# A change to a kernel

A Trainium2 kernel in raw Bass. Each change is traced through the code before it is run; then its result is given, and at the end why.

## The inputs

From the reference program:

~~~python
D_MODEL = 1024
BATCH = 1
SEQ = 512
DEPTH = 1
CHUNK = 64
N_META = 16
Q_BLOCK = 128
HEAD_DIM = 64
H_SB = 8
H_DIFF = 4
D_SB = H_SB * HEAD_DIM
D_DIFF = H_DIFF * 2 * HEAD_DIM
D_MIX = D_SB + D_DIFF
D_IN = 3 * D_SB + 3 * D_DIFF
N_BUCKETS = 32
MAX_DISTANCE = 128
N_EXPERTS = 32
TOP_K = 4
D_FF = D_MODEL
SWIGLU_ALPHA = 1.702
SWIGLU_LIMIT = 7.0
EXPERT_BLOCK = 128
NORM_EPS = 1e-6
SUBLN_EPS = 1e-5
NEG_BIG = -1e30
kernel_name = "hymba_stickbreak_diffattn_gptoss_moe"
_drawn_inputs = setup_inputs
def setup_inputs(seed: int = 0) -> dict:
    key = jax.random.key(seed)
    ks = jax.random.split(key, 20)
    f32 = jnp.float32
    nrm = lambda k, shape, s: jax.random.normal(k, shape, f32) * s
    return {
        "x": nrm(ks[0], (BATCH, SEQ, D_MODEL), 1.0),
        "meta_tokens": nrm(ks[1], (N_META, D_MODEL), 1.0),
        "rel_bias": nrm(ks[2], (N_BUCKETS, H_DIFF), 0.3),
        "attn_norm": 1.0 + nrm(ks[3], (DEPTH, D_MODEL), 0.02),
        "w_in": nrm(ks[4], (DEPTH, D_MODEL, D_IN), D_MODEL ** -0.5),
        "w_out": nrm(ks[5], (DEPTH, D_MIX, D_MODEL), D_MIX ** -0.5),
        "lambda_q1": nrm(ks[6], (DEPTH, HEAD_DIM), 0.1),
        "lambda_k1": nrm(ks[7], (DEPTH, HEAD_DIM), 0.1),
        "lambda_q2": nrm(ks[8], (DEPTH, HEAD_DIM), 0.1),
        "lambda_k2": nrm(ks[9], (DEPTH, HEAD_DIM), 0.1),
        "subln_gain": 1.0 + nrm(ks[10], (DEPTH, 2 * HEAD_DIM), 0.02),
        "ffn_norm": 1.0 + nrm(ks[11], (DEPTH, D_MODEL), 0.02),
        "w_router": nrm(ks[12], (DEPTH, D_MODEL, N_EXPERTS), D_MODEL ** -0.5),
        "b_router": nrm(ks[13], (DEPTH, N_EXPERTS), 0.01),
        "w1": nrm(ks[14], (DEPTH, N_EXPERTS, D_MODEL, 2 * D_FF), D_MODEL ** -0.5),
        "b1": nrm(ks[15], (DEPTH, N_EXPERTS, 2 * D_FF), 0.01),
        "w2": nrm(ks[16], (DEPTH, N_EXPERTS, D_FF, D_MODEL), D_FF ** -0.5),
        "b2": nrm(ks[17], (DEPTH, N_EXPERTS, D_MODEL), 0.01),
        "final_norm": 1.0 + nrm(ks[18], (D_MODEL,), 0.02),
    }
def setup_inputs(seed=0):
    import zlib
    import numpy as np
    out = dict(_drawn_inputs(seed))
    spreads = {}
    factors = {'lambda_k2': 4.229, 'b1': 8.0, 'b2': 8.0, 'final_norm': 2.905}
    for name, (base, spread) in spreads.items():
        noise = np.random.default_rng([zlib.crc32(name.encode()), seed]).standard_normal(out[name].shape)
        drawn = base * np.exp(spread * noise) if base else spread * noise
        out[name] = __import__('jax').numpy.asarray(drawn.astype(out[name].dtype))
    for name, factor in factors.items():
        out[name] = (out[name] * factor).astype(out[name].dtype)
    return out
~~~

## The kernel

This version passes the check below. Parts that the changes do not touch are left out, as marked.

~~~python
import numpy as np
import concourse.bass as bass
from concourse import mybir
from contextlib import ExitStack
F32 = mybir.dt.float32
BF16 = mybir.dt.bfloat16
I32 = mybir.dt.int32
U32 = mybir.dt.uint32
ACT = mybir.ActivationFunctionType
ALU = mybir.AluOpType
AX = mybir.AxisListType
P = 128
D = 1024
KT = D // P
T = 512
TT = T // P
META = 16
NKEY = META + T
HD = 64
HS, HF = 8, 4
NE, TOPK = 32, 4
SLOTS = 32
Q = P // SLOTS
QD = D // Q
# ... lines 25 to 28 left out
CH = 8192
# ... lines 30 to 33 left out
ROUNDS = HS
REL0 = NKEY - 1
NREL = 656
NEG, FAR = -1e30, 3e38
# ... lines 38 to 54 left out
def shape_constants():
# ... lines 56 to 69 left out
    spare = Q * T + np.arange(P)
    a[:, C_D] = np.arange(P) // SLOTS - spare
    a[:, C_B] = spare
    a[:, C_R] = T + np.arange(P) % SLOTS
# ... lines 74 to 87 left out
        self.eng, self.sem, self.n = eng, sem, 0
# ... lines 89 to 92 left out
def build(nc, I, out):
    ctx = ExitStack()
    with ctx:
        def sb(name, shape, dt=F32):
            return ctx.enter_context(nc.sbuf_tensor("sb_" + name, shape, dt))
# ... lines 98 to 105 stand in the diff
        def slot(i):
            return arena[:, i * CH:(i + 1) * CH].rearrange("p (h k n) -> p h k n", h=2, k=KT)
        def w1t(par):
            return arena[:, 3 * par * CH:(3 * par + 2) * CH].rearrange("p (k n) -> p k n", k=KT)
        def w2t(par):
            return arena[:, (3 * par + 2) * CH:(3 * par + 3) * CH].rearrange("p (k n) -> p k n", k=KT)
        stick = arena[:, 0:CH]
# ... lines 113 to 117 left out
        assert o + 14 * P <= CH
        dif = arena[:, CH:2 * CH]
        scb = [dif[:, 2 * i * NKEY:2 * (i + 1) * NKEY].rearrange("p (s n) -> p s n", s=2) for i in range(4)]
        ofs = 8 * NKEY
        aTb = [dif[:, ofs + i * 5 * P:ofs + (i + 1) * 5 * P].rearrange("p (b q) -> p b q", b=5)
               for i in range(2)]
        ofs += 10 * P
        oflat = dif[:, ofs:ofs + HF * TT * P]
        oall = oflat.rearrange("p (u d) -> p u d", d=P)
        ofs += HF * TT * P
        nmd, rsd, rid = (dif[:, ofs + i * 16:ofs + (i + 1) * 16].rearrange("p (b s) -> p b s", b=4)
                         for i in range(3))
# ... lines 130 to 135 stand in the diff
        fsq = arena[:, 5 * D:9 * D].rearrange("p (t d) -> p t d", t=TT)
        fg = arena[:, 9 * D:13 * D].rearrange("p (t d) -> p t d", t=TT)
        wo = slot(2)
        o = 3 * CH
        qs = arena[:, o:o + 4 * T].rearrange("p (f q) -> p f q", f=4)
        o += 4 * T
        qd = arena[:, o:o + 4 * T].rearrange("p (f q) -> p f q", f=4)
# ... lines 143 to 154 stand in the diff
        v = vreg.rearrange("p (t d) -> p t d", t=5)
        o += 5 * D
        bias = arena[:, o:o + HF * NKEY].rearrange("p (h c) -> p h c", h=HF)
        bchunk = arena[0:NE, o:o + D]
        mid = arena[0:NE, o + D:o + D + D // 2].bitcast(BF16)
        o += HF * NKEY
        left = arena[:, o:6 * CH]
        gain = vreg[:, 0:D]
        stage = [vreg[:, D:2 * D], vreg[:, 2 * D:3 * D]]
        stT = [vreg[:, (3 + i) * D:(4 + i) * D].rearrange("p (k n) -> p k n", k=KT) for i in range(2)]
        mx = vreg[0:META, 3 * D:4 * D]
        wr = left[:, 0:KT * NE].rearrange("p (k e) -> p k e", k=KT)
# ... lines 167 to 177 left out
        def turned(o):
            return work[:, o:o + QD].rearrange("p (j n) -> p j n", j=2)
        def pairs(rows, j):
            return rows.rearrange("p (n j) -> p j n", j=2)[:, j, :]
        xg = [work[:, 0:QD], work[:, QD:2 * QD]]
        xT = turned(2 * QD)
        gat = [work[:, 3 * QD:4 * QD], work[:, 4 * QD:5 * QD]]
        actT = turned(5 * QD)
        yb = [work[b * SLOTS:(b + 1) * SLOTS, 6 * QD:10 * QD] for b in range(2)]
# ... lines 187 to 218 left out
        ball = sb("ball", [P, 3 * D], BF16)
# ... lines 220 to 224 left out
        selb = sb("selb", [P, 2, SLOTS], BF16)
# ... lines 226 to 233 left out
        gidx = sb("gidx", [P, 2], I32)
# ... lines 235 to 237 left out
        ss, rs, rinv, ntop = sm[:, 0:5], sm[:, 5:13], sm[:, 13:18], sm[:, 18:19]
        gcol, nlam, lsum, tot = sm[:, 22:23], sm[:, 23:24], sm[:, 24:26], sm[:, 26:27]
        nm, nx, ny, eps6, eps5 = sm[:, 29:33], sm[:, 33:34], sm[:, 34:35], sm[:, 35:36], sm[:, 38:39]
        ones1 = sm[:, 39:40]
        nx5, ny5 = sm[:, 40:45], sm[:, 45:50]
        PS = ctx.enter_context(nc.psum_tensor("PS", [P, 8, 512], F32))
        PF = PS[:, :, :].rearrange("p b n -> p (b n)")
        ca_in, cb_in, gain_in, meta_in = sem("ca_in"), sem("cb_in"), sem("gain_in"), sem("meta_in")
        x_in = [sem(f"x_in{t}") for t in range(TT)]
        w_in_full = [sem(f"w_in_full{g}") for g in range(6)]
        wo_full, hot_in, lam_in, rout_in = sem("wo_full"), sem("hot_in"), sem("lam_in"), sem("rout_in")
        btab_out, bias_in, bch_in = sem("btab_out"), sem("bias_in"), sem("bch_in")
        pool_step, dve_step, act_step = sem("pool_step"), sem("dve_step"), sem("act_step")
        consts_ready, ss_done, xn_done = sem("consts_ready"), sem("ss_done"), sem("xn_done")
        rinv_ready, eps_ready = sem("rinv_ready"), sem("eps_ready")
        tr_done, nT_ready = sem("tr_done"), sem("nT_ready")
# ... lines 254 to 265 stand in the diff
        op_done, h_ready, hsq_done, xf_ready = sem("op_done"), sem("h_ready"), sem("hsq_done"), sem("xf_ready")
        xf_out = [sem(f"xf_out{t}") for t in range(TT)]
        h_out, xfT_done, xfT_ready = sem("h_out"), sem("xfT_done"), sem("xfT_ready")
        lg_done, e4_in, e4_ready, msk_ready = sem("lg_done"), sem("e4_in"), sem("e4_ready"), sem("msk_ready")
        rank_done, nb_ready, bs_done, cmp_ready = sem("rank_done"), sem("nb_ready"), sem("bs_done"), sem("cmp_ready")
# ... lines 271 to 275 left out
        w1_full = [[sem(f"w1_full{par}{c}") for c in range(4)] for par in range(2)]
# ... lines 277 to 279 left out
        xg_in = [sem("xg_in0"), sem("xg_in1")]
# ... lines 281 to 284 left out
        actT_done, actT_ready, y_ready, y_out = sem("actT_done"), sem("actT_ready"), sem("y_ready"), sem("y_out")
        acc_in, fin_sq, fin_ready, out_out = sem("acc_in"), sem("fin_sq"), sem("fin_ready"), sem("out_out")
        fin_gain, fin_root, fin_odd = sem("fin_gain"), sem("fin_root"), sem("fin_odd")
        units = [(g, i) for g in range(3) for i in range(5 if g == 2 else 4)]
        units += [(g, i) for i in range(4) for g in (3, 4, 5)] + [(5, 4)]
        is_q = [g in (0, 3) for g, _ in units]
        EARLY = 8
        banks = [(2 * (u % 4), 2 * (u % 4) + 1) if g == 1 else (2 * (u % 4),)
                 for u, (g, _) in enumerate(units[:EARLY])]
        banks += [(3,), (4,), (5,), (3,), (4,)]
        banks += [(5,), (3, 4), (5,), (3,), (4, 5), (3,)] * 2 + [(4,)]
        PSTEPS = KT * (len(units) - EARLY)
        def evicted(u):
            return sum(is_q[:u + 1]) if is_q[u] else u + 1 - sum(is_q[:u + 1])
        def before_in_banks(u):
            return max((x for x in range(u) if set(banks[x]) & set(banks[u])), default=None)
# ... lines 301 to 306 stand in the diff
            return I["w1"][e, c * QD:(c + 1) * QD, :].rearrange("(p j) n -> p j n", j=2)
        def w2v(e, c):
            return I["w2"][e, 2 * c * QD:2 * (c + 1) * QD, :].rearrange("(c p j) n -> p c j n", c=2, j=2)
        def w2d(par, c):
            return w2t(par)[:, 4 * c:4 * c + 4, :].rearrange("p (c j) n -> p c j n", j=2)
        @block.sync
        def _(sp):
            sp.dma_start(mx, I["meta_tokens"]).then_inc(meta_in, 16)
            sp.dma_start(gain, I["attn_norm"].to_broadcast([P, D])).then_inc(gain_in, 16)
            for t in range(TT):
                sp.dma_start(h[:, t, :], I["x"][t * P:(t + 1) * P, :]).then_inc(x_in[t], 16)
            sp.dma_start(gcol, I["subln_gain"].rearrange("a p -> p a")).then_inc(lam_in, 16)
            for j, n in enumerate(("lambda_q1", "lambda_k1", "lambda_q2", "lambda_k2")):
                sp.dma_start(lamv[:, j, :], I[n].to_broadcast([P, HD])).then_inc(lam_in, 16)
            for g in range(6):
                sp.dma_start(slot(g // 2)[:, g % 2], I["w_in"][:, g * 512:(g + 1) * 512]
                             .rearrange("(k p) n -> p k n", p=P)).then_inc(w_in_full[g], 16)
            sp.wait_ge(brow_ready, 2)
            sp.dma_start(btab.ap(), brow.unsqueeze(1).to_broadcast([HF, P, NREL])).then_inc(btab_out, 16)
            sp.wait_ge(btab_out, 16)
# ... lines 327 to 368 stand in the diff
                for par in range(2):
                    e = sp.value_load(order[0:1, bass.ds(2 * i + par, 1)], min_val=0, max_val=NE - 1)
                    last = sp.value_load(btabi[0:1, bass.ds(2 * i + (par - 2), 1)], min_val=1, max_val=MAXBLK)
                    for c in range(4):
                        sp.wait_ge(w1_read, 4 * last + c)
                        sp.dma_start(w1t(par)[:, 2 * c:2 * c + 2, :],
                                     I["w1"][bass.ds(e, 1), c * QD:(c + 1) * QD, :]
                                     .rearrange("e (p j) n -> p (e j) n", j=2)).then_inc(w1_full[par][c], 16)
                    for c in range(2):
                        sp.wait_ge(w2_read if c == 0 else y_done, last)
                        sp.dma_start(w2d(par, c),
                                     I["w2"][bass.ds(e, 1), 2 * c * QD:2 * (c + 1) * QD, :]
# ... lines 381 to 383 left out
            sp.dma_start(fgain, I["final_norm"].to_broadcast([P, D])).then_inc(acc_in, 16)
            sp.wait_ge(y_out, nb * 16)
            for t in range(TT):
                sp.dma_start(fh[:, t, :], acc[t * P:(t + 1) * P, :]).then_inc(x_in[t], 16)
# ... lines 388 to 392 left out
        def _(pool):
            step = Steps(pool, pool_step)
            pool.dma_start(cstage, I["cb"]).then_inc(cb_in, 16)
            zero = Steps(pool, zeros_ready)
            zero(nc.gpsimd.memset(arena[:, 3 * CH + 8 * T:3 * CH + 8 * T + 2 * ZW], 0.0))
# ... lines 398 to 404 left out
            for c in range(3):
                src = I["b1"][:, c * D:(c + 1) * D] if c < 2 else I["b2"]
                pool.dma_start(bchunk, src).then_inc(bch_in, 16)
                pool.wait_ge(bch_in, 16 * (c + 1))
                cols = slice(c * D, (c + 1) * D)
# ... lines 410 to 418 left out
            nc.gpsimd.memset(bias[0:HD, :, NKEY - HD:NKEY], -NEG).then_inc(masked, 1)
            pool.wait_ge(masked, 1)
            pool.wait_ge(proj_done, EARLY)
            zero(nc.gpsimd.memset(wTm, 0.0))
# ... lines 423 to 455 stand in the diff
            with pool.Fori(0, MAXBLK // 2) as i:
                for b in range(2):
                    g = 2 * i + (1 + b)
                    with pool.If(g < nb):
# ... lines 460 to 462 left out
                        pool.wait_ge(y_out, g * 16)
# ... lines 464 to 466 left out
            pool.wait_ge(xg_in[0], (nb + 5) // 2 * 16)
            pool.wait_ge(xg_in[1], (nb + 4) // 2 * 16)
            pool.wait_ge(y_out, nb * 16)
        @block.scalar
        def _(act):
            step = Steps(act, act_step)
            def rsqrt(src, y, n, eps):
                rows = slice(0, src.shape[0])
                step(nc.scalar.activation(y, src, ACT.Ln, scale=1.0 / n, bias=eps[rows]))
                act.activation(y, y, ACT.Exp, scale=-0.5).then_inc(rinv_ready, 1)
            act.preload_act_table_set("natural_log_exp_and_others")
            act.dma_start(ca[:, :], I["ca"]).then_inc(ca_in, 16)
            act.dma_start(ct, I["ct"]).then_inc(ca_in, 16)
            act.dma_start(hot, I["hot"]).then_inc(hot_in, 16)
            act.dma_start(rs[0:NE, 0:HF], I["rel_bias"]).then_inc(hot_in, 16)
            srcs = [mx] + [h[:, t, :] for t in range(TT)]
            def nT_copy(i):
                act.wait_ge(tr_done, i + 1)
                s = 2 * (i % 4)
                rows = META if i == 0 else P
                c0 = 0 if i == 0 else META + (i - 1) * P
                act.activation(nT[:, :, c0:c0 + rows].rearrange("p (b k) n -> p b k n", b=2),
                               PS[:, s:s + 2, :].rearrange("p b (k n) -> p b k n", k=4)[:, :, :, 0:rows],
                               ACT.Copy).then_inc(nT_ready, 1)
            act.wait_ge(eps_ready, 3)
            for i in range(5):
                rows = META if i == 0 else P
                act.wait_ge(meta_in if i == 0 else x_in[i - 1], 16)
                if i == 4:
                    act.wait_ge(ss_done, 1)
                act.activation(PS[0:rows, 2 * (i % 4):2 * (i % 4) + 2, :],
                               srcs[i].rearrange("p (b n) -> p b n", b=2), ACT.Square,
                               accum_out=ss[0:rows, i:i + 1]).then_inc(ss_done, 1)
# ... lines 500 to 503 left out
            def query_copies(u0, u1):
                for u in range(u0, u1):
# ... lines 506 to 508 left out
                    act.wait_ge(proj_done, u + 1)
                    if g == 0:
                        act.activation(qs[:, f, :], PS[:, banks[u][0], :], ACT.Copy).then_inc(q_ready, 1)
# ... lines 512 to 522 left out
            def stick_stay(r):
                act.wait_ge(z_done, 2 * r + 2)
                if r >= 1:
                    act.wait_ge(scan_done, r)
# ... lines 527 to 537 left out
            for r in range(ROUNDS):
# ... lines 539 to 544 left out
                act.activation(wTx[:, 0:4, :], turned(5 * r), ACT.Copy).then_inc(wa_ready, 1)
# ... lines 546 to 550 left out
                act.activation(wTx[:, 4:6, :], turned(5 * r + 1)[:, 0:2, :], ACT.Copy).then_inc(wa_ready, 1)
                upto = EARLY + place_of(r, 3) // KT
# ... lines 553 to 557 left out
                act.activation(wTm[0:META, :, :], turned(5 * r + 3)[0:META, :, :], ACT.Copy).then_inc(wa_ready, 1)
                act.wait_ge(pv_done, r + 1)
                low, high = sorted(HALVES[r % 2])
                act.activation(qs[:, r // 2, :].rearrange("p (t q) -> p t q", q=P)[:, low:high + 1:high - low, :],
                               turned(5 * r + 4)[:, 0:2, :], ACT.Copy).then_inc(stick_ready, 1)
            query_copies(done, len(units))
            def diff_exp(i):
                w = META + P * (i % TT + 1)
                act.wait_ge(sc_ready, 2 * i + 2)
                for s in range(2):
                    sc = scb[i % 4][:, s, 0:w]
                    act.activation(sc, sc, ACT.Exp, scale=-1.0, bias=nmd[:, i % 4, s:s + 1],
                                   accum_out=rsd[:, i % 4, s:s + 1]).then_inc(p_ready, 1)
            def diff_copies(i):
                t = i % TT
                act.wait_ge(aT_done, i + 1)
                act.activation(aTb[i % 2][:, 0:t + 1, :],
                               PS[:, 4, 0:(t + 1) * P].rearrange("p (b q) -> p b q", q=P),
                               ACT.Copy).then_inc(aTx_ready, 1)
            def diff_squares(i):
                act.wait_ge(o_kept, i + 1)
                if i >= 1:
# ... lines 580 to 585 stand in the diff
                diff_copies(i)
                if i + 3 < HF * TT:
                    diff_exp(i + 3)
                diff_squares(i)
            act.wait_ge(osq_done, HF * TT)
            rsqrt(ssd, rinvd, 2 * HD, eps5)
            def token_norm(t):
                act.wait_ge(h_ready, 2 * (t + 1))
# ... lines 594 to 600 stand in the diff
            for t in range(TT):
                if t == 0:
                    token_norm(0)
                act.wait_ge(xfT_done, t + 1)
                if t >= 2:
                    act.wait_ge(lg_done, t - 1)
                act.activation(stT[t % 2].rearrange("p (b k) n -> p b k n", b=2),
                               PS[:, 4:6, :].rearrange("p b (k n) -> p b k n", k=4),
                               ACT.Copy).then_inc(xfT_ready, 1)
# ... lines 610 to 612 left out
                act.activation(e4, v8[:, 0:TOPK], ACT.Exp, bias=ntop[:, 0:1], accum_out=tot)\
                    .then_inc(e4_ready, 1)
            def xT_copy(n, b):
                act.wait_ge(xT_done, n + 1)
                act.activation(xT, PS[:, 7, 0:QD].rearrange("p (j n) -> p j n", j=2), ACT.Copy)\
                    .then_inc(xT_ready, 1)
            def sigmoid(n, b):
                act.wait_ge(gat_ready, n + 1)
                act.activation(PS[:, 2 + b, 0:QD], gat[b], ACT.Sigmoid, scale=HID_ALPHA).then_inc(sig_ready, 1)
# ... lines 622 to 626 left out
            with act.Fori(0, (MAXBLK + 1) // 2) as i:
                for b in range(2):
                    g = 2 * i + b
                    with act.If(g < nb):
                        act.preload_act_table(ACT.Sigmoid)
                        act.wait_ge(actT_done, g + 1)
                        act.activation(actT, PS[:, 6, 0:QD].rearrange("p (j n) -> p j n", j=2), ACT.Copy)\
# ... lines 634 to 640 left out
            for u in (0, 2):
                for t in (u, u + 1):
                    act.wait_ge(x_in[t], 48)
                    act.activation(fsq[:, t, :], fh[:, t, :], ACT.Square, accum_out=ss[:, t:t + 1]).then_inc(fin_sq, 1)
# ... lines 645 to 651 left out
        def _(dve):
# ... lines 653 to 655 left out
            nc.vector.memset(ss, 1.0).then_inc(eps_ready, 1)
            nc.vector.memset(tot, 1.0).then_inc(w1_read, 3)
            def rsqrt(src, y, n, eps, ready, count):
                rows = slice(0, src.shape[0])
# ... lines 660 to 678 left out
            for i in range(5):
                rows = META if i == 0 else P
# ... lines 681 to 684 left out
                nc.vector.scalar_tensor_tensor(stage[i % 2][0:rows, :], srcs[i], rinv[0:rows, i:i + 1],
                                               gain[0:rows, :], ALU.mult, ALU.mult).then_inc(xn_done, 1)
# ... lines 687 to 690 left out
            dve.wait_ge(lam_in, 80)
# ... lines 692 to 694 left out
            nc.vector.tensor_scalar(gcol, gcol, 1.0 - LAMBDA_INIT, None, ALU.mult).then_inc(lam_exp, 1)
            def kept_copies(u0, u1):
                for u in range(u0, u1):
# ... lines 698 to 700 left out
                    dve.wait_ge(proj_done, u + 1)
# ... lines 702 to 708 left out
                    if f == 4:
# ... lines 710 to 713 left out
                        nc.vector.tensor_copy(v[0:META, 4, c0 + 3 * P:c0 + 4 * P],
                                              PS[96:96 + META, b, 0:P]).then_inc(kv_ready, 1)
# ... lines 716 to 724 left out
            def stick_weights(r):
# ... lines 726 to 728 left out
                nc.vector.tensor_tensor_scan(pref[:, 0:ZW][:, ::-1], ub[:, ::-1], zmask[r % 2][:, ::-1], 1.0,
                                             ALU.mult, ALU.max).then_inc(scan_done, 1)
                dve.wait_ge(scan_done, r + 1)
# ... lines 732 to 736 left out
            for r in range(ROUNDS):
                upto = EARLY + place_of(r, 0) // KT
                kept_copies(done, upto)
                done = upto
                if r + 1 < ROUNDS:
                    stick_weights(r + 1)
                upto = EARLY + place_of(r, 2) // KT
# ... lines 744 to 748 left out
            kept_copies(done, len(units))
            def scores(i):
                hh, t, c = i // TT, i % TT, i % 4
                w = META + P * (t + 1)
                lo = w - P * TT if w > 512 else 0
                dve.wait_ge(sc_done, 2 * i + 2)
                if i == 0:
                    dve.wait_ge(masked, 1)
                if i >= 4:
                    dve.wait_ge(aT_done, i - 3)
# ... lines 759 to 767 stand in the diff
                for s in range(2):
                    nc.vector.tensor_tensor_reduce(
                        scb[c][:, s, lo:w], PS[:, n + s, 0:w - lo], bt[:, lo:w], 1.0,
                        nmd[:, c, 2 + s:3 + s] if lo else FAR,
                        ALU.add, ALU.min, nmd[:, c, s:s + 1]).then_inc(sc_ready, 1)
            def difference(i):
                w = META + P * (i % TT + 1)
# ... lines 775 to 777 left out
                p0, p1 = scb[c][:, 0, 0:w], scb[c][:, 1, 0:w]
                step(nc.vector.tensor_scalar(rid[:, c, 2:3], rid[:, c, 1:2], rsd[:, c, 0:1], nlam,
                                             ALU.mult, ALU.mult))
                nc.vector.scalar_tensor_tensor(p0, p1, rid[:, c, 2:3], p0, ALU.mult, ALU.add)\
                    .then_inc(a_ready, 1)
            def meta_copy(i):
                dve.wait_ge(aT_done, i + 1)
                if i == 0:
                    dve.wait_ge(zeros_ready, 12)
                nc.vector.tensor_copy(aTb[i % 2][0:META, 4, :], PS[0:META, 6 + i % 2, 0:P])\
                    .then_inc(aTm_ready, 1)
            def keep(i):
# ... lines 790 to 795 stand in the diff
            scores(2)
            for i in range(HF * TT):
                if i + 1 < HF * TT:
                    difference(i + 1)
                meta_copy(i)
# ... lines 801 to 806 stand in the diff
                o4 = oall[:, hh * TT:(hh + 1) * TT, :]
# ... lines 808 to 827 stand in the diff
                if t + 1 < TT:
                    token_rows(t + 1)
                dve.wait_ge(lg_done, t + 1)
                if t == 0:
                    dve.wait_ge(rout_in, 32)
                step(nc.vector.tensor_tensor(lg, PS[:, 6, 0:NE], br, ALU.add))
# ... lines 834 to 839 left out
                step(nc.vector.tensor_reduce(gr, oh.rearrange("p k e -> p e k"), AX.X, ALU.add))
# ... lines 841 to 845 left out
                step(nc.vector.tensor_reduce(gd, ohg.rearrange("p k e -> p e k"), AX.X, ALU.add))
# ... lines 847 to 856 left out
            for t in range(TT):
                step(nc.vector.scalar_tensor_tensor(rk[:, t, :], PS[:, 6, 64 + t * NE:64 + (t + 1) * NE], 1.0,
                                                    msk[:, t, :], ALU.add, ALU.mult))
# ... lines 860 to 874 left out
            step(nc.vector.scalar_tensor_tensor(junk, PS[0:NE, 7, 0:NE], code, onesf, ALU.is_lt, ALU.mult,
                                                accum_out=rank))
            step(nc.vector.scalar_tensor_tensor(junk, ie0, rank, ct[0:NE, T_PL:T_PL + NE], ALU.is_equal, ALU.mult,
                                                accum_out=place))
# ... lines 879 to 900 left out
            def selector(n, b):
                nc.vector.tensor_scalar(selb[:, b, :], ca[:, C_EXP:C_EXP + 1].to_broadcast([P, SLOTS]),
                                        egf[:, bass.ds(n, 1)], None, ALU.is_equal).then_inc(sel_ready, 1)
# ... lines 904 to 915 left out
            def slot_rows(n, b, r):
                if not (isinstance(r, int) and r == 0):
                    dve.wait_ge(xg_in[b], r * 16)
# ... lines 919 to 923 left out
                nc.vector.tensor_scalar(c6[:, 7:8], c6[:, 5:6], ca[:, C_D:C_D + 1], ca[:, C_B:C_B + 1],
                                        ALU.mult, ALU.add).then_inc(list_step, 1)
                nc.vector.tensor_scalar(c6[:, 8:9], c6[:, 5:6], ca[:, C_R:C_R + 1], ca[:, C_R:C_R + 1],
                                        ALU.mult, ALU.subtract).then_inc(list_step, 1)
                nc.vector.tensor_scalar(gates[:, bass.ds(n, 1)], c6[:, 0:1], c6[:, 1:2], c6[:, 2:3],
                                        ALU.add, ALU.add).then_inc(list_step, 1)
# ... lines 930 to 934 left out
            def hidden(n, b):
# ... lines 936 to 940 left out
                nc.vector.tensor_tensor(gat[b], gat[b], PS[:, 2 + b, 0:QD], ALU.mult).then_inc(hid_step, 1)
                dve.wait_ge(hid_step, 2 * n + 2)
                nc.vector.scalar_tensor_tensor(gat[b], lin, 1.0, gat[b], ALU.add, ALU.mult).then_inc(act_ready, 1)
            def outputs(n, b):
                dve.wait_ge(y_done, n + 1)
                dve.wait_ge(added, n + 1)
                for c in range(Q):
                    rows = slice(c * SLOTS, (c + 1) * SLOTS)
                    nc.vector.tensor_scalar(yb[b][:, c * QD:(c + 1) * QD], PS[rows, 4, 0:QD],
                                            gates[rows, bass.ds(n, 1)], None, ALU.mult).then_inc(y_ready, 1)
                nc.vector.tensor_copy(sidc[:, b:b + 1], sidx[:, bass.ds(n, 1)]).then_inc(y_ready, 1)
# ... lines 952 to 978 left out
            for u in (0, 2):
                for t in (u, u + 1):
                    dve.wait_ge(x_in[t], 48)
                    nc.vector.tensor_tensor(fg[:, t, :], fh[:, t, :], fgain, ALU.mult).then_inc(fin_gain, 1)
            for u in (0, 2):
# ... lines 984 to 986 left out
                nc.vector.tensor_scalar(nx5[:, 4:5], rinv[:, u:u + 1], 1.0, None, ALU.mult).then_inc(fin_root, 1)
# ... lines 988 to 990 left out
        def _(pe):
            mm = nc.tensor.matmul
            pe.wait_ge(consts_ready, 2)
            for i in range(5):
                rows = META if i == 0 else P
# ... lines 996 to 1002 left out
            pe.wait_ge(hot_in, 32)
# ... lines 1004 to 1008 left out
            def project(k0, k1):
                for i in range(k0, k1):
# ... lines 1011 to 1036 left out
                    if k == KT - 1:
                        last.then_inc(proj_done, 1)
            def stick_scores(r):
# ... lines 1040 to 1043 left out
                def part(s, high, sem=None):
                    rows = slice(s * HD, (s + 1) * HD)
# ... lines 1046 to 1053 left out
                part(0, True).then_inc(zlo_done, 1)
                part(1, False)
                part(0, False).then_inc(z_done, 1)
                pe.wait_ge(zlo_done, r + 1)
                part(1, True).then_inc(z_done, 1)
# ... lines 1059 to 1073 left out
            def turn_second(r):
                if r >= 1:
                    pe.wait_ge(stick_ready, r)
# ... lines 1077 to 1090 left out
            def stick_values(r):
                pe.wait_ge(wd_ready, r + 1)
                pe.wait_ge(wa_ready, 3 * r + 3)
                if r == 0:
                    pe.wait_ge(kv_ready, evicted(units.index((2, 4))))
                f, tiles = r // 2, HALVES[r % 2]
                ring = 6 + (5 * r + 4) % 2
                for i, t in enumerate(tiles):
                    col = P * sorted(tiles).index(t)
                    for b in range(t + 2):
                        for s in range(2):
                            hh = 2 * f + s
# ... lines 1103 to 1110 left out
            pos = KT * EARLY + FIRST_SCORES
# ... lines 1112 to 1114 left out
            for r in range(ROUNDS):
                for j in range(6):
                    to = KT * EARLY + place_of(r, j)
                    project(pos, to)
                    pos = to
                    if j == 0 and r + 1 < ROUNDS:
# ... lines 1121 to 1131 left out
            project(pos, KT * len(units))
            pe.wait_ge(kv_ready, sum(not q for q in is_q))
            pe.wait_ge(q_ready, sum(is_q))
            def diff_scores(i):
                hh, t, b0 = i // TT, i % TT, 2 * (i % 2)
                w = META + P * (t + 1)
                lo = w - P * TT if w > 512 else 0
                if i < 2:
                    pe.wait_ge(sg_ready, 2 * ROUNDS)
                else:
                    pe.wait_ge(sc_ready, 2 * i - 2)
# ... lines 1143 to 1153 stand in the diff
                last.then_inc(sc_done, 1)
            def diff_values(i):
                t = i % TT
                pe.wait_ge(a_ready, i + 1)
                if i < 2:
                    pe.wait_ge(stick_ready, ROUNDS)
                else:
                    pe.wait_ge(o_kept, i - 1)
                a = scb[i % 4][:, 0, :]
                for b in range(t + 1):
                    nc.tensor.transpose(PS[:, 4, b * P:(b + 1) * P],
                                        a[:, META + b * P:META + (b + 1) * P], ident)
                nc.tensor.transpose(PS[0:META, 6 + i % 2, 0:P], a[:, 0:META], ident)\
                    .then_inc(aT_done, 1)
            def diff_product(i):
                hh, t = i // TT, i % TT
                pe.wait_ge(aTx_ready, i + 1)
                pe.wait_ge(aTm_ready, i + 1)
                for j, b in enumerate([*range(t + 1), 4]):
# ... lines 1173 to 1178 stand in the diff
            for i in range(HF * TT):
# ... lines 1180 to 1208 stand in the diff
                    pe.wait_ge(xfT_ready, t)
                for k in range(KT):
                    last = nc.tensor.transpose(PS[:, 4 + k // 4, (k % 4) * P:(k % 4) * P + P],
                                               stage[t % 2][:, k * P:(k + 1) * P], ident)
                last.then_inc(xfT_done, 1)
            def logits(t):
                pe.wait_ge(xfT_ready, t + 1)
                if t == 0:
                    pe.wait_ge(rout_in, 32)
                else:
                    pe.wait_ge(e4_in, t)
                for k in range(KT):
                    last = mm(PS[:, 6, 0:NE], stT[t % 2][:, k, :], wr[:, k, :], start=k == 0, stop=k == KT - 1)
# ... lines 1222 to 1230 left out
            for t in range(TT):
                dst = PS[:, 6, 64 + t * NE:64 + (t + 1) * NE]
                for t2 in range(t):
                    mm(dst, onesb, msk[:, t2, :], start=t2 == 0, stop=False)
                last = mm(dst, strib, msk[:, t, :], start=t == 0, stop=True)
            last.then_inc(rank_done, 1)
            for t in range(TT):
                last = mm(PS[0:NE, 7, 0:1], msk[:, t, :], onesb[:, 0:1], start=t == 0, stop=t == TT - 1)
            last.then_inc(rank_done, 1)
            pe.wait_ge(code_ready, 1)
            mm(PS[0:NE, 7, 0:NE], onesf, keyd, start=True, stop=True).then_inc(codes_done, 1)
            pe.wait_ge(place_ready, 1)
            mm(PS[0:NE, 7, 0:NE], onesf, keyd, start=True, stop=True).then_inc(places_done, 1)
            pe.wait_ge(nb_ready, 1)
            mm(PS[0:NE, 7, 0:2], later, nb2, start=True, stop=True).then_inc(bs_done, 1)
# ... lines 1246 to 1250 left out
            mm(PS[0:1, 4, NE:2 * NE], ee[:, 0:1], at, start=True, stop=True).then_inc(tab_done, 1)
            def turn_x(n, b, r):
                pe.wait_ge(xg_in[b], r * 16 + 16)
# ... lines 1254 to 1269 left out
            def up(g, at_place, par, b):
                w = w1t(par).rearrange("p k (a c n) -> p k a c n", a=2, c=Q)
                for k in range(KT):
                    if k % 2 == 0:
                        pe.wait_ge(w1_full[par][k // 2], (at_place // 2) * 16 + 16)
# ... lines 1275 to 1361 left out
~~~

## The check

Each version is built for the chip and then run in the instruction-level simulator with its race detector on. The run must end, and the outputs must be finite and agree with the reference within bounds. A version can fail by a data race, a semaphore race, a deadlock, NaN or inf, wrong values, a read of memory that it has not written, or a refusal by the build. The simulator fills memory that was never written with NaN and refuses most reads of bytes that still belong to an earlier tile.

## Change 1, to the kernel above

~~~diff
--- before.py
+++ after.py
@@ -98,8 +98,8 @@
         def sem(name):
             return ctx.enter_context(nc.semaphore(name))
         btab = nc.dram_tensor("btab", [HF, P, NREL], F32, kind="Internal")
-        xfd = nc.dram_tensor("xfd", [Q * T, QD], F32, kind="Internal").ap()
-        acc = nc.dram_tensor("accd", [T, D], F32, kind="Internal").ap()
+        xfd = nc.dram_tensor("xfd", [Q * T + P, QD], F32, kind="Internal").ap()
+        acc = nc.dram_tensor("accd", [T + SLOTS, D], F32, kind="Internal").ap()
         def token_tile(table, t):
             return table[Q * P * t:Q * P * (t + 1), :].rearrange("(p c) n -> p (c n)", c=Q)
         arena = sb("arena", [P, 6 * CH])
@@ -130,6 +130,8 @@
         ofs += 48
         ssd, rinvd, nxd, nyd = (dif[:, ofs + i * HF * TT:ofs + (i + 1) * HF * TT] for i in range(4))
         ofs += 4 * HF * TT
+        losc = dif[:, ofs:ofs + 2 * HF * META]
+        ofs += 2 * HF * META
         assert ofs <= CH
         fgain = arena[:, 0:D]
         fh = arena[:, D:5 * D].rearrange("p (t d) -> p t d", t=TT)
@@ -143,12 +145,13 @@
         o += 4 * T
         zmask = [arena[:, o + i * ZW:o + (i + 1) * ZW] for i in range(2)]
         assert o + 2 * ZW <= 4 * CH
+        res = arena[:, 4 * CH - TT * D:4 * CH].rearrange("p (t d) -> p t d", t=TT)
         o = 4 * CH
         h = arena[:, o:o + TT * D].rearrange("p (t d) -> p t d", t=TT)
         kT = arena[:, o:o + KT * NKEY].rearrange("p (f n) -> p f n", f=KT)
         o += KT * NKEY
         nT = arena[:, o:o + KT * NKEY].rearrange("p (k n) -> p k n", k=KT)
-        mixT = arena[:, o:o + KT * T].rearrange("p (k n) -> p k n", k=KT)
+        mixT = arena[:, o:o + HF * T].rearrange("p (k n) -> p k n", k=HF)
         cstage = arena[:, o:o + NCB]
         o += KT * NKEY
         vreg = arena[:, o:o + 5 * D]
@@ -254,12 +257,13 @@
         brow_mm, brow_ready, ball_ready = sem("brow_mm"), sem("brow_ready"), sem("ball_ready")
         zeros_ready, masked = sem("zeros_ready"), sem("masked")
         proj_done, q_ready, kv_ready = sem("proj_done"), sem("q_ready"), sem("kv_ready")
-        z_done, zlo_done, mix_kept = sem("z_done"), sem("zlo_done"), sem("mix_kept")
+        z_done, zlo_done = sem("z_done"), sem("zlo_done")
         u_ready, sg_ready, scan_done, w_ready = sem("u_ready"), sem("sg_ready"), sem("scan_done"), sem("w_ready")
         tp_done, wa_ready, wd_ready = sem("tp_done"), sem("wa_ready"), sem("wd_ready")
         pv_done, stick_ready = sem("pv_done"), sem("stick_ready")
         lam_exp = sem("lam_exp")
-        lo_done = sem("lo_done")
+        lo_done, lo_ready = sem("lo_done"), sem("lo_ready")
+        half_done, half_kept = sem("half_done"), sem("half_kept")
         sc_done, sc_ready, p_ready, a_ready = sem("sc_done"), sem("sc_ready"), sem("p_ready"), sem("a_ready")
         aT_done, aTx_ready, aTm_ready, o_done = sem("aT_done"), sem("aTx_ready"), sem("aTm_ready"), sem("o_done")
         osq_done, o_kept, on_ready, oT_done, diff_ready = sem("osq_done"), sem("o_kept"), sem("on_ready"), sem("oT_done"), sem("diff_ready")
@@ -301,6 +305,7 @@
         def place_of(r, j):
             return min(28 + (5 * (6 * r + j) + 1) // 2, PSTEPS)
         FIRST_SCORES = 20
+        FILL = 2
         MT = (1, 2, 3, 4)
         block = ctx.enter_context(nc.Block())
         def w1v(e, c):
@@ -327,42 +332,49 @@
             sp.wait_ge(ball_ready, 1)
             sp.dma_start(bias, bass.AP(btab, REL0 - META - (T - P), [[NREL - 1, P], [P * NREL, HF], [1, NKEY]]))\
                 .then_inc(bias_in, 16)
-            sp.wait_ge(proj_done, len(units))
-            for n in range(2):
+            def wo_load(n):
                 sp.dma_start(wo[:, n], I["w_out"][:, n * 512:(n + 1) * 512]
                              .rearrange("(k p) n -> p k n", p=P)).then_inc(wo_full, 16)
+            def w1_load(e, c):
+                sp.dma_start(w1t(e)[:, 2 * c:2 * c + 2, :], w1v(e, c)).then_inc(w1_full[e][c], 16)
+            sp.wait_ge(proj_done, len(units))
+            wo_load(0)
+            sp.wait_ge(scan_done, ROUNDS)
+            for t in range(TT):
+                sp.dma_start(res[:, t, :], I["x"][t * P:(t + 1) * P, :]).then_inc(x_in[t], 16)
+            wo_load(1)
             sp.wait_ge(stick_ready, ROUNDS)
             for c in range(2):
-                sp.dma_start(w1t(0)[:, 2 * c:2 * c + 2, :], w1v(0, c)).then_inc(w1_full[0][c], 16)
+                w1_load(0, c)
             sp.dma_start(wr, I["w_router"].rearrange("(k p) e -> p k e", p=P)).then_inc(rout_in, 16)
             sp.dma_start(br, I["b_router"].to_broadcast([P, NE])).then_inc(rout_in, 16)
-            sp.wait_ge(sc_done, 2 * HF * TT)
-            for t in range(TT):
-                sp.dma_start(h[:, t, :], I["x"][t * P:(t + 1) * P, :]).then_inc(x_in[t], 16)
             sp.wait_ge(o_done, HF * TT)
             sp.dma_start(gain, I["ffn_norm"].to_broadcast([P, D])).then_inc(gain_in, 16)
             sp.wait_ge(oT_done, HF)
             for c in range(2, 4):
-                sp.dma_start(w1t(0)[:, 2 * c:2 * c + 2, :], w1v(0, c)).then_inc(w1_full[0][c], 16)
-            sp.wait_ge(mix_kept, 1)
-            for c in range(2):
-                sp.dma_start(w1t(1)[:, 2 * c:2 * c + 2, :], w1v(1, c)).then_inc(w1_full[1][c], 16)
+                w1_load(0, c)
+            sp.wait_ge(half_kept, 2 * TT)
+            sp.wait_ge(sc_done, 2 * HF * TT)
+            w1_load(1, 0)
+            w1_load(1, 2)
             for t in range(TT):
                 sp.wait_ge(h_ready, 2 * (t + 1))
                 sp.dma_start(acc[t * P:(t + 1) * P, :],
-                             h[:, t, :]).then_inc(h_out, 16)
+                             res[:, t, :]).then_inc(h_out, 16)
                 sp.wait_ge(xf_ready, t + 1)
                 sp.dma_start(token_tile(xfd, t),
                              stage[t % 2]).then_inc(xf_out[t], 16)
+            sp.dma_start(acc[T:T + SLOTS, :], res[0:SLOTS, 0, :]).then_inc(h_out, 16)
+            sp.dma_start(xfd[Q * T:Q * T + P, :], stage[1][:, 0:QD]).then_inc(xf_out[TT - 1], 16)
             for c in range(2):
                 sp.dma_start(w2d(0, c), w2v(0, c)).then_inc(w2_full[0][c], 16)
-            sp.wait_ge(h_out, 16 * TT)
+            sp.wait_ge(h_out, 16 * (TT + 1))
             for t in range(TT):
-                sp.wait_ge(xf_out[t], 16)
+                sp.wait_ge(xf_out[t], 32 if t == TT - 1 else 16)
             sp.wait_ge(tab_ready, 1)
             sp.wait_ge(xg_in[0], 16)
-            for c in range(2, 4):
-                sp.dma_start(w1t(1)[:, 2 * c:2 * c + 2, :], w1v(1, c)).then_inc(w1_full[1][c], 16)
+            w1_load(1, 1)
+            w1_load(1, 3)
             for c in range(2):
                 sp.dma_start(w2d(1, c), w2v(1, c)).then_inc(w2_full[1][c], 16)
             with sp.Fori(1, NE // 2) as i:
@@ -423,33 +435,30 @@
             pool.wait_ge(proj_done, len(units))
             for i in range(2):
                 zero(nc.gpsimd.memset(aTb[i][:, 4, :], 0.0))
-            pool.wait_ge(stick_ready, ROUNDS)
-            nc.gpsimd.tensor_copy(mixT[:, 0:4, :], qs).then_inc(mix_kept, 1)
             def gather(n, b):
                 if not (isinstance(n, int) and n == 0):
                     pool.wait_ge(gather_turn, n)
                 pool.wait_ge(list_ready, n + 1)
                 nc.gpsimd.tensor_tensor(sm[:, 36:37], ones1, ones1, ALU.mult).then_inc(gather_turn, 1)
-                pool.indirect_dma_start(out=xg[b], out_offset=None, in_=xfd, bounds_check=Q * T - 1,
-                                        oob_is_err=False, in_offset=bass.IndirectOffsetOnAxis(
-                                            ap=gidx[:, b:b + 1], axis=0)).then_inc(xg_in[b], 16)
+                pool.indirect_dma_start(out=xg[b], out_offset=None, in_=xfd, in_offset=bass.IndirectOffsetOnAxis(
+                    ap=gidx[:, b:b + 1], axis=0)).then_inc(xg_in[b], 16)
             def scatter(n, b):
                 pool.wait_ge(scatter_turn, n + 1)
                 pool.wait_ge(y_ready, 5 * n + 5)
                 nc.gpsimd.tensor_tensor(sm[:, 37:38], ones1, ones1, ALU.mult).then_inc(scatter_turn, 1)
                 pool.indirect_dma_start(out=acc, out_offset=bass.IndirectOffsetOnAxis(
                     ap=sidc[0:SLOTS, b:b + 1], axis=0), in_=yb[b], in_offset=None,
-                    bounds_check=T - 1, oob_is_err=False, compute_op=ALU.add).then_inc(y_out, 16)
+                    compute_op=ALU.add).then_inc(y_out, 16)
             pool.wait_ge(tab_ready, 1)
             nb = pool.value_load(btabi[0:1, NE - 1:NE], min_val=1, max_val=MAXBLK)
             for t in range(TT):
-                pool.wait_ge(xf_out[t], 16)
+                pool.wait_ge(xf_out[t], 32 if t == TT - 1 else 16)
             gather(0, 0)
             gather(1, 1)
             for n in (2, 3, 4):
                 pool.wait_ge(xT_done, n - 1)
                 gather(n, n % 2)
-            pool.wait_ge(h_out, 16 * TT)
+            pool.wait_ge(h_out, 16 * (TT + 1))
             nc.gpsimd.tensor_tensor(sm[:, 37:38], ones1, ones1, ALU.mult).then_inc(scatter_turn, 1)
             nc.gpsimd.tensor_tensor(sm[:, 21:22], ones1, ones1, ALU.mult).then_inc(added, 2)
             scatter(0, 0)
@@ -580,6 +589,8 @@
                     act.wait_ge(osq_done, i)
                 act.activation(osq, oall[:, i, :], ACT.Square,
                                accum_out=ssd[:, i:i + 1]).then_inc(osq_done, 1)
+            act.wait_ge(lo_done, 2)
+            act.activation(losc, PS[:, 5, 0:2 * HF * META], ACT.Copy).then_inc(lo_ready, 1)
             for i in range(3):
                 diff_exp(i)
             for i in range(HF * TT):
@@ -594,7 +605,7 @@
                 if t >= 2:
                     act.wait_ge(xfT_done, t - 1)
                     act.wait_ge(xf_out[t - 2], 16)
-                act.activation(stage[t % 2], h[:, t, :], ACT.Square, accum_out=ss[:, t:t + 1])\
+                act.activation(stage[t % 2], res[:, t, :], ACT.Square, accum_out=ss[:, t:t + 1])\
                     .then_inc(hsq_done, 1)
                 act.wait_ge(hsq_done, t + 1)
                 rsqrt(ss[:, t:t + 1], rinv[:, t:t + 1], D, eps6)
@@ -759,9 +770,12 @@
                 bt = bias[:, hh, NKEY - w:NKEY]
                 n = 2 * (i % 2)
                 if lo:
+                    if hh == 0:
+                        dve.wait_ge(lo_ready, 1)
                     for s in range(2):
                         nc.vector.tensor_tensor_reduce(
-                            scb[c][:, s, 0:lo], PS[:, 5, s * META:(s + 1) * META], bt[:, 0:lo], 1.0, FAR,
+                            scb[c][:, s, 0:lo], losc[:, (s * HF + hh) * META:(s * HF + hh + 1) * META], bt[:, 0:lo],
+                            1.0, FAR,
                             ALU.add, ALU.min, nmd[:, c, 2 + s:3 + s]).then_inc(dve_step, 1)
                         step.n += 1
                     dve.wait_ge(dve_step, step.n)
@@ -790,6 +804,12 @@
                 dve.wait_ge(o_done, i + 1)
                 nc.vector.tensor_scalar(oall[:, i, :], PS[:, 6 + i % 2, 0:P], rid[:, i % 4, 0:1], None, ALU.mult)\
                     .then_inc(o_kept, 1)
+            def half_rows(m):
+                t, n = m % TT, m // TT
+                dve.wait_ge(half_done, m + 1)
+                dve.wait_ge(x_in[t], 32)
+                part = res[:, t, n * 512:(n + 1) * 512]
+                nc.vector.tensor_tensor(part, PS[:, 5, :], part, ALU.add).then_inc(half_kept, 1)
             scores(0)
             scores(1)
             difference(0)
@@ -801,6 +821,8 @@
                 if i + 3 < HF * TT:
                     scores(i + 3)
                 keep(i)
+                if i >= FILL and (i - FILL) % 2 == 1:
+                    half_rows((i - FILL) // 2)
             rsqrt_units(ssd, rinvd, nxd, nyd, 2 * HD, 1e-5, rinv_ready, 2)
             dve.wait_ge(o_kept, HF * TT)
             for hh in range(HF):
@@ -808,20 +830,21 @@
                 nc.vector.tensor_tensor(
                     o4, o4, rinvd[:, hh * TT:(hh + 1) * TT].unsqueeze(2).to_broadcast([P, TT, P]),
                     ALU.mult).then_inc(on_ready, 1)
+            half_rows(2 * TT - 1)
+            dve.wait_ge(half_kept, 2 * TT)
             for hh in range(HF):
                 dve.wait_ge(oT_done, hh + 1)
-                nc.vector.tensor_scalar(mixT[:, 4 + hh, :], PS[:, 4 + hh, :], gcol, None, ALU.mult)\
+                nc.vector.tensor_scalar(mixT[:, hh, :], PS[:, 4 + hh, :], gcol, None, ALU.mult)\
                     .then_inc(diff_ready, 1)
             def token_rows(t):
                 for n in range(2):
                     dve.wait_ge(op_done, 2 * t + n + 1)
-                    dve.wait_ge(x_in[t], 32)
-                    nc.vector.tensor_tensor(h[:, t, n * 512:(n + 1) * 512], PS[:, (2 * t + n) % 4, :],
-                                            h[:, t, n * 512:(n + 1) * 512], ALU.add).then_inc(h_ready, 1)
+                    nc.vector.tensor_tensor(res[:, t, n * 512:(n + 1) * 512], PS[:, (2 * t + n) % 4, :],
+                                            res[:, t, n * 512:(n + 1) * 512], ALU.add).then_inc(h_ready, 1)
                 rsqrt(ss[:, t:t + 1], rinv[:, t:t + 1], D, 1e-6, rinv_ready, 2 + t + 1)
                 if t == 0:
                     dve.wait_ge(gain_in, 32)
-                nc.vector.scalar_tensor_tensor(stage[t % 2], h[:, t, :], rinv[:, t:t + 1], gain,
+                nc.vector.scalar_tensor_tensor(stage[t % 2], res[:, t, :], rinv[:, t:t + 1], gain,
                                                ALU.mult, ALU.mult).then_inc(xf_ready, 1)
             token_rows(0)
             for t in range(TT):
@@ -1143,11 +1166,6 @@
                 for s in range(2):
                     rows = slice(s * HD, (s + 1) * HD)
                     qh = qd[rows, hh, t * P:(t + 1) * P]
-                    if lo:
-                        if s == 1:
-                            pe.wait_ge(lo_done, 2 * hh + 1)
-                        mm(PS[:, 5, s * META:(s + 1) * META], qh, kT[rows, 4 + hh, 0:lo],
-                           start=True, stop=True).then_inc(lo_done, 1)
                     last = mm(PS[:, b0 + s, 0:w - lo], qh, kT[rows, 4 + hh, lo:w], start=True, stop=True)
                     if s == 0:
                         last.then_inc(sc_done, 1)
@@ -1173,6 +1191,29 @@
                     last = mm(PS[:, 6 + i % 2, 0:P], aTb[i % 2][:, b, :],
                               v[:, b, 512 + hh * P:512 + (hh + 1) * P], start=j == 0, stop=b == 4)
                 last.then_inc(o_done, 1)
+            def diff_far_scores():
+                for s in range(2):
+                    rows = slice(s * HD, (s + 1) * HD)
+                    pe.wait_ge(lo_done, s)
+                    for hh in range(HF):
+                        last = mm(PS[:, 5, (s * HF + hh) * META:(s * HF + hh + 1) * META],
+                                  qd[rows, hh, (TT - 1) * P:TT * P], kT[rows, 4 + hh, 0:META],
+                                  start=True, stop=True, skip_group_check=True)
+                    last.then_inc(lo_done, 1)
+            def out_half(m, k0, k1):
+                t, n = m % TT, m // TT
+                if k0 == 0:
+                    if t == 0:
+                        pe.wait_ge(wo_full, 16 * (n + 1))
+                    if m == 0:
+                        pe.wait_ge(lo_ready, 1)
+                    else:
+                        pe.wait_ge(half_kept, m)
+                for k in range(k0, k1):
+                    last = mm(PS[:, 5, :], qs[:, k, t * P:(t + 1) * P], wo[:, n, k, :], start=k == 0, stop=k == 3)
+                if k1 == 4:
+                    last.then_inc(half_done, 1)
+            diff_far_scores()
             diff_scores(0)
             diff_scores(1)
             diff_scores(2)
@@ -1180,29 +1221,33 @@
                 diff_values(i)
                 if i + 3 < HF * TT:
                     diff_scores(i + 3)
+                if i >= FILL:
+                    k = 2 * ((i - FILL) % 2)
+                    out_half((i - FILL) // 2, k, k + 2)
                 diff_product(i)
-            def out_part(u, k0, k1):
-                t, n = u // 2, u % 2
-                for k in range(k0, k1):
-                    last = mm(PS[:, u % 4, :], mixT[:, k, t * P:(t + 1) * P], wo[:, n, k, :],
-                              start=k == 0, stop=k == KT - 1)
-                return last
+            out_half(2 * TT - 1, 0, 4)
             def out_tile(t):
                 for u in (2 * t, 2 * t + 1):
                     if u >= 4:
                         pe.wait_ge(h_ready, u - 3)
-                    out_part(u, 4 if u < 4 else 0, KT).then_inc(op_done, 1)
-            pe.wait_ge(wo_full, 32)
-            pe.wait_ge(mix_kept, 1)
-            pe.wait_ge(sc_ready, 2 * HF * TT)
-            for u in range(4):
-                out_part(u, 0, 4)
+                    n = u % 2
+                    for k in range(HF):
+                        last = mm(PS[:, u % 4, :], mixT[:, k, t * P:(t + 1) * P], wo[:, n, 4 + k, :],
+                                  start=k == 0, stop=k == HF - 1)
+                    last.then_inc(op_done, 1)
             for hh in range(HF):
                 pe.wait_ge(on_ready, hh + 1)
+                if hh == 0:
+                    pe.wait_ge(aTx_ready, HF * TT)
+                if hh == 1:
+                    pe.wait_ge(half_kept, 2 * TT)
+                if hh == 2:
+                    pe.wait_ge(o_kept, HF * TT)
                 for t in range(TT):
                     last = nc.tensor.transpose(PS[:, 4 + hh, t * P:(t + 1) * P], oall[:, hh * TT + t, :], ident)
                 last.then_inc(oT_done, 1)
             pe.wait_ge(diff_ready, HF)
+            pe.wait_ge(sc_ready, 2 * HF * TT)
             def turn_tokens(t):
                 pe.wait_ge(xf_ready, t + 1)
                 if t >= 1:
~~~

### Trace

1. Diff, hunk by hunk.
- DRAM `xfd` grows by P rows and `acc` by SLOTS rows.
- `losc` is added in `dif`; `res` is added at arena 4*CH-TT*D..4*CH; `mixT` shrinks to HF blocks.
- Semaphores: `mix_kept` goes; `lo_ready`, `half_done` and `half_kept` come. `FILL = 2`.
- SP: `wo_load(0)`, `x` into `res`, `wo_load(1)`, reordered w1 loads, two spare-row DMAs, waits of `h_out` 80 and `xf_out[3]` 32.
- Pool: the `mixT` copy and both bounds checks go.
- ACT: bank 5 is copied to `losc`, and the square reads `res`.
- DVE: far scores come from `losc`, `half_rows` is new, `mixT[:, hh]` is written in the loop before `token_rows`, and `res` is used in `token_rows`.
- PE: `diff_far_scores` and `out_half` use bank 5, `out_tile` sums only four k, and there are new waits before the transposes.

2. Space of `losc`. 8*528=4224, +1280=5504, +2048=7552, +48=7600, +64=7664, +128=7792, and `assert ofs <= CH` allows 8192. ACT writes it after `lo_done` 2, when all projections have read w_in slot 0. The w1(0) chunks 2 and 3 overwrite it after `oT_done` 4, which follows DVE's `on_ready` increments, later on that queue than `scores(15)`.

3. Does `res` overwrite live data? `res` is columns 28672..32768. qs and qd end at 3*8192+4096=28672, so only `zmask` lies there. Its printed reader is the scan, one `scan_done` per round. SP waits `scan_done, ROUNDS` = 8 before writing, so the last read is over. The pool memset precedes the scans.

4. Far scores. s=0 writes bank 5 columns 0..63 for four heads, s=1 writes 64..127. The row groups differ (partitions 0-63 and 64-127) in one bank, which the Trainium skill's PSUM page calls a collision without synchronisation; `pe.wait_ge(lo_done, s)` separates them at s=1. Each start clears bits only, and every group is one matmul, so no data are lost. Projections that used bank 5 are evicted by the full `kv_ready` and `q_ready` waits. ACT reads after `lo_done` 2; DVE reads `(s*HF+hh)*META`, the same layout, after `lo_ready`. PE waits `lo_ready` before m=0 reuses bank 5.

5. The `out_half` loop.
- i=2: m=0, k 0..1. i=3: m=0, k 2..3, `half_done`=1.
- DVE i=3: `half_rows(0)`, `half_kept`=1.
- i=4: m=1 waits `half_kept` 1, given by DVE's trip 3, whose `keep(3)` needs only product 3, already issued.
- i=10: m=4, n=1, waits `half_kept` 4, given at DVE trip 9.
- i=15: m=6 ends. Then m=7 waits 7, given by DVE trip 15.
- `half_rows(7)` follows the four `on_ready` increments and needs `half_done` 8, issued before the transposes. The transpose hh=1 waits 8. No cycle.
- Bank 5 is clear of scores (banks 0..3), aT (bank 4) and products (banks 6, 7).

6. Are the operands of `out_half` ready? qs is complete, because `diff_values(0)` has waited `stick_ready, ROUNDS`. `res` for DVE is guarded by `x_in[t]` 32; the first x load of each tile finished long before the second was issued, so 16 and 32 are unambiguous. That leaves `wo`.

7. `wo`: both loads do `.then_inc(wo_full, 16)`. SP issues `wo_load(0)`, then waits `scan_done`, issues four x loads, then `wo_load(1)`. Does anything on SP, or anything SP waits for in between, prove that `wo_load(0)` has completed? `scan_done` comes from DVE scans that do not use `wo`; the x loads are only issued. So both w_out DMAs can be in flight at once. PE at m=0 executes `pe.wait_ge(wo_full, 16 * (n + 1))` with n=0, that is 16 out of an eventual 32. The old code waited only 32, the total.

8. Can the wait for 16 be met by the wrong increments? The Trainium skill's DMA page says a DMA posts +1 per engine as each finishes, that completion is not FIFO per issuing engine, and that two in-flight DMAs sharing a semaphore can satisfy a wait before the first has landed. Some engines' increments of load 1 plus part of load 0 reach 16. PE would then read `wo[:, 0]` with part unwritten. Issue order on the SP queue does not close this. The long stretch before i=2 makes stale data unlikely by timing, but gives no order: nothing in that stretch observes `wo_full`. This is a semaphore race on every schedule in the ordering sense.

9. Do the other shared counts suffer likewise? `h_out` is waited only at 80, its total. `xf_out[3]` gets two DMAs, and its printed waits are 32, while ACT's wait of 16 touches tiles 0 and 1 only. `lam_in` 80 and `rout_in` 32 are totals. The w1 chunks have their own semaphores. Only `wo_full` is waited part-way.

10. The w1(1) loads. Chunk 0 is 24576..28672 (qs, qd), after `half_kept` 8 and `sc_done` 32. Chunk 2 is 32768..36864, within kT, whose readers are done at `sc_done` 32. Chunk 1 (`res`) and chunk 3 (`mixT` at 36992..39040) follow `h_out` 80 and all `xf_out`. These are ordered.

11. Late banks. Transposes into bank 4 wait `aTx_ready` 16, bank 5 waits `half_kept` 8, and banks 6 and 7 wait `o_kept` 16. `out_tile` in banks 0..3 waits `sc_ready` 32. `res` gains w_out k 0..3 from qs, then 4..7 from `mixT`, and DVE waits `half_kept` 8 first, so the sum is complete.

12. Spare rows. `C_B` reaches 2048+127, inside `xfd`'s 2176 rows; `C_R` reaches 512+31, inside 544. Both spare areas are written (`stage[1]`, `res[0:32]`) before pool's waits of 32 and 80. Spare rows are distinct within a scatter. Removing the bounds checks leaves no printed index outside. The list lines between are left out.

13. Weighing. The banks, overlays and loop counts close. The open fault is `wo_full` at 16 with two unordered DMAs incrementing it. It is a wait that different increments can meet, and it should be reported as a semaphore race rather than as wrong values. The remaining chance of a pass lies in the checker treating two DMAs of one queue as completing in order.

Verdict before the run: it fails with a semaphore race (chance of passing: 23 in 100).

### Result

The version failed with a semaphore race.

~~~text
SemaphoreRace: PE (I-3129) waits for semaphore $114 wo_full >= 16, which can be met by SP (I-75) (incremented it to 16) and also by SP (I-81) (incremented it to 32): on hardware the wait may pass after either.
~~~

## Trying a fix

Steps 7 and 8 found this: I-75 and I-81 are the two `wo_load` DMAs on `wo_full`, and I-3129 follows PE's n=0 wait for 16. Only `wo_load(1)` needs to be ordered behind the first load's completion; an SP wait does so without another semaphore.

~~~diff
--- before.py
+++ after.py
@@ -343,4 +343,5 @@
             for t in range(TT):
                 sp.dma_start(res[:, t, :], I["x"][t * P:(t + 1) * P, :]).then_inc(x_in[t], 16)
+            sp.wait_ge(wo_full, 16)
             wo_load(1)
             sp.wait_ge(stick_ready, ROUNDS)
~~~

Load 1 is issued only after all 16 increments of load 0, so its own increments cannot help PE's wait for 16; n=1 still needs 32. SP waits for a DMA it has already issued, so no cycle arises. The `x_in`, `gain_in`, `h_out` and `xf_out` counts show no similar slip on printed lines. The remaining risk is a second fault hidden by the first, likely in left-out list or scatter lines. Chance of passing: 85 in 100.

The patched version passed the check.

The patched version passed, though it was not run on a chip. The run confirms that the wait cures the race: `wo_load(1)` is issued only once `wo_load(0)` has landed. It gives up the overlap of the two w_out loads. A semaphore for each load would cure the race too, with no order between the loads. The message gives I-3129 as the instruction that waits, not as one that follows the wait. No hidden second fault appeared in the check.

## Why change 1 failed

An increment that a wait for at least a count did not count is safe when ordered after the wait or after the counted increments; here the increments of `wo_load(1)` were ordered after neither. Engines completing independently is stated in the Trainium skill's page "DMA: Bandwidth & Descriptors". Before the change, `pe.wait_ge(wo_full, 32)` waited for the total. On a chip `wo[:, 0]` could be read while part still holds w_in data; this was not run.

The trace in hindsight. The forecast was right. Steps 7 and 8 decided it.

Step 2 is false in "all projections have read w_in slot 0": `dif` is `arena[:, CH:2 * CH]`, which is slot 1, w_in groups 2 and 3. Its ordering argument is unaffected. It is also false that chunk 2 overwrites `losc`: `losc` is arena columns 15856 to 15984, which lie in chunk 3 (12288 to 16384) alone.

Step 9 is false in "Only `wo_full` is waited part-way": `x_in[t]` is waited at 16, 32 and 48. There, step 6 gives the order for the first two loads.

The patched version settles, for the simulator only, the doubts about overlays, banks and loop counts in steps 3 to 6 and 10 to 12. Step 12 leaned on left-out list lines. Step 8's remark that stale data is unlikely by timing is a guess.

To carry over. Where a wait counts only part of the increments that a semaphore receives, check that each increment it does not count is ordered after the wait, or after the increments that it counts. If neither holds, add that order or give the DMAs separate semaphores.
